# A change to a kernel

A Trainium2 kernel in Tile. Each change is traced through the code before it is run; then its result is given, and at the end why.

## The inputs

From the reference program:

~~~python
D_MODEL = 1024
BATCH = 1
SEQ = 256
DEPTH = 2
N_MIXERS = 2
N_RET = (DEPTH + 1) // 2
N_LRU = DEPTH // 2
RET_HEADS = D_MODEL // 256
RET_DK = 256
RET_DV = 2 * RET_DK
RET_QK_W = RET_HEADS * RET_DK
RET_V_W = RET_HEADS * RET_DV
RET_CHUNK = 128
ROPE_BASE = 10000.0
LRU_WIDTH = 1536
LRU_BLOCK = 256
LRU_BLOCKS = LRU_WIDTH // LRU_BLOCK
LRU_CONV = 4
LRU_C = 8.0
D_FF = ((8 * D_MODEL // 3 + 255) // 256) * 256
NORM_EPS = 1e-6
DEPTH_2 = 1
GRID_W = 64
CTX_LEN = 256
D_MIX = D_MODEL
HEAD_DIM = 64
RW_W = D_MIX // 4
RW_H = RW_W // HEAD_DIM
RW_DH = HEAD_DIM
RW_LW = 64
RW_LA = 64
RW_LG = 128
NA_W = D_MIX // 2
NA_H = NA_W // HEAD_DIM
NA_KR = 8
NA_KC = 16
SC_W = D_MIX - RW_W - NA_W
SC_K = 3
PEER_H = 8
PEER_NKEYS = 128
PEER_N = PEER_NKEYS * PEER_NKEYS
PEER_DQ = 256
PEER_TOPK = 16
PEER_CHUNK = 128
GN_EPS = 64e-5
NEG_INF = -1e30
IN_SPLITS = (RW_W, RW_W, RW_W, 2 * RW_LW, 2 * RW_LA, RW_LG, NA_W, NA_W, NA_W, SC_W, SC_W, SC_W)
D_IN = sum(IN_SPLITS)
def setup_inputs(seed=0):
    out = dict(first_inputs(seed))
    for name, value in second_inputs(seed + 1).items():
        if name != "x":
            out[name + "_2"] = value
    return out
def setup_inputs(seed=0):
    import zlib
    import numpy as np
    out = dict(_drawn_inputs(seed))
    spreads = {}
    factors = {'lru_gate_b': 8.0,
     'ctx_2': 4.643,
     'ada_b_2': 5.884,
     'norm1_g_2': 8.0,
     'norm2_g_2': 22.01,
     'rw_w_up_2': 64.0,
     'rw_a0_2': 200.0,
     'rw_a_up_2': 37.682,
     'rw_k_k_2': 200.0,
     'rw_k_a_2': 200.0,
     'rw_lnx_g_2': 200.0,
     'na_rpb_2': 200.0,
     'peer_q_w_2': 2.994,
     'peer_sub_keys_2': 3.002,
     'peer_u_2': 3.339,
     'peer_v_2': 2.968,
     'final_g_2': 22.529,
     'c_ctx_2': 2.94,
     'rw_w0_2': 8.0}
    for name, (base, spread) in spreads.items():
        noise = np.random.default_rng([zlib.crc32(name.encode()), seed]).standard_normal(out[name].shape)
        drawn = base * np.exp(spread * noise) if base else spread * noise
        out[name] = jnp.asarray(drawn.astype(out[name].dtype))
    for name, factor in factors.items():
        out[name] = (out[name] * factor).astype(out[name].dtype)
    return out
~~~

## The kernel

This version passes the check below. Parts that the changes do not touch are left out, as marked.

~~~python
import numpy as np
from contextlib import ExitStack
import concourse.bass as bass
import concourse.tile as tile
from concourse import mybir
F32 = mybir.dt.float32
F32R = mybir.dt.float32r
BF = mybir.dt.bfloat16
I32 = mybir.dt.int32
U32 = mybir.dt.uint32
AF = mybir.ActivationFunctionType
OP = mybir.AluOpType
AX = mybir.AxisListType
PSUM = bass.MemoryType.PSUM
# ... lines 15 to 29 left out
def layout(inp):
# ... lines 31 to 33 left out
    o["ctx"] = g["ctx_2"][0]
# ... lines 35 to 57 left out
    for n, s in zip("r k v w a g q K V b c x".split(), (256, 256, 256, 128, 128, 128, 512, 512, 512, 256, 256, 256)):
# ... lines 59 to 81 left out
    for name, a in [("conv_w", cols(g["lru_conv_w"][0])), ("conv_b", cols(g["lru_conv_b"][0])),
# ... lines 83 to 88 left out
        p.append(a)
# ... lines 90 to 120 left out
class Weights:
# ... lines 122 to 133 left out
    def make(self, i):
# ... lines 135 to 138 left out
        pool = k.wpools[i % len(k.wpools)]
        hi = pool.tile([128, 1024], F32R, name="whi")
        lo = pool.tile([128, 1024], F32R, name="wlo")
        nc.scalar.activation(hi, st, AF.Copy)
        nc.vector.tensor_tensor(lo, st, hi.bitcast(F32), OP.subtract)
        self.tiles[i] = (hi, lo)
class Kernel:
    def __init__(self, tc, I, out, dbg=None):
        self.tc, self.nc, self.I, self.out, self.dbg = tc, tc.nc, I, out, dbg or {}
# ... lines 148 to 153 stand in the diff
    def rsqrt(self, src, scale, eps, n=1):
        nc, sm = self.nc, self.sm
        v = sm.tile([128, n], F32, name="nv")
        h = sm.tile([128, n], F32, name="nh")
        y = sm.tile([128, n], F32, name="ny")
        a = sm.tile([128, n], F32, name="na")
        i = sm.tile([128, n], I32, name="ni")
        nc.vector.tensor_scalar(v, src, scale, eps, OP.mult, OP.add)
        nc.vector.tensor_scalar(h, v, -0.5, None, OP.mult)
        nc.vector.tensor_scalar(i, v.bitcast(I32), 1, None, OP.logical_shift_right)
        nc.vector.tensor_scalar(y.bitcast(I32), i, -1.0, float(0x5f3759df), OP.mult, OP.add)
        for _ in range(3):
            if n == 1:
                nc.vector.scalar_tensor_tensor(a, y, y, h, OP.mult, OP.mult)
            else:
                nc.vector.tensor_tensor(a, y, y, OP.mult)
                nc.vector.tensor_tensor(a, a, h, OP.mult)
            nc.vector.scalar_tensor_tensor(y, a, 1.5, y, OP.add, OP.mult)
        return y
    def rstd(self, parts):
        nc = self.nc
        ss = self.sm.tile([128, 2], F32, name="ss")
        for i, p in enumerate(parts):
            j = self.wk.tile([128, 512], BF, name="junk")
            nc.scalar.activation(j, p, AF.Square, accum_out=ss[:, i:i + 1])
        s1 = self.sm.tile([128, 1], F32, name="s1")
        nc.vector.tensor_tensor(s1, ss[:, 0:1], ss[:, 1:2], OP.add)
        return self.rsqrt(s1, 1.0 / D, EPS)
    def halves(self, x):
        return [x[:, 0:512], x[:, 512:1024]]
    def transpose4(self, src, n):
        pt = self.pt.tile([128, 4, 128], F32, name="pt")
        for j in range(n):
            self.nc.tensor.transpose(pt[:, j, :], src[:, j * 128:(j + 1) * 128], self.ident)
        return pt[:, :n, :]
    def split(self, src, hi, lo):
        self.nc.scalar.activation(hi, src, AF.Copy)
        self.nc.vector.tensor_tensor(lo, src, hi.bitcast(F32), OP.subtract)
    def mm3(self, out, xh, xl, wh, wl, first, last):
        mm = self.nc.tensor.matmul
        mm(out, xh, wh, start=first, stop=False)
        mm(out, xh, wl, start=False, stop=False)
        mm(out, xl, wh, start=False, stop=last)
    def grow(self, i):
# ... lines 198 to 200 left out
    def norm_T(self, t, g):
        nc = self.nc
        r = self.rstd(self.halves(self.x[t]))
        for h in range(2):
            s = slice(h * 512, h * 512 + 512)
            xn = self.wk.tile([128, 512], F32, name="T0")
# ... lines 207 to 209 left out
            self.split(p, self.xh[:, h * 4:h * 4 + 4, ts], self.xl[:, h * 4:h * 4 + 4, ts])
    def in_chunk(self, t, ps, q, ci, nb=512):
# ... lines 212 to 218 left out
    def out_chunk(self, t, i, n, ci, ah, al, done):
        wh, wl = self.W.get(ci)
        if i == 0:
            self.po[t] = [self.acc.tile([128, 512], F32, name="acc") for _ in range(2)]
        for h in range(2):
            s = slice(h * 512, h * 512 + 512)
            self.mm3(self.po[t][h], ah, al, wh[:, s], wl[:, s], i == 0, i == n - 1)
        if i == n - 1:
            done(t, self.po[t])
    def residual(self, g):
        def done(t, po):
            nc = self.nc
            r = self.rstd(po)
            for h in range(2):
                s = slice(h * 512, h * 512 + 512)
                m = self.wk.tile([128, 512], F32, name="T1")
                nc.vector.scalar_tensor_tensor(m, po[h], r, g[:, s], OP.mult, OP.mult)
# ... lines 236 to 250 left out
    def retention(self):
        nc, I, wk = self.nc, self.I, self.wk
        ci, co = self.W.add(I["w_ret_in"]), self.W.add(I["w_ret_out"])
        st = {}
        def in_step(t, i):
# ... lines 256 to 262 left out
            if q == 0:
                st[t] = self.acc.tile([128, 512], F32, name="acc")
# ... lines 265 to 267 left out
        def qk(t, h, ps):
            p = ps.rearrange("p (a b) -> p a b", b=128)
            a = wk.tile([128, 4, 128], F32, name="T1")
            b = wk.tile([128, 4, 128], F32, name="T2")
# ... lines 272 to 276 left out
            pt = self.transpose4(o.rearrange("p a b -> p (a b)"), 4)
            st["qk", t, h] = self.act.tile([128, 4, 128], F32, name="Q")
            nc.scalar.activation(st["qk", t, h], pt, AF.Copy)
        def val(t, h, ps):
            st["v", t, h] = self.act.tile([128, 512], F32, name="Q")
            nc.scalar.activation(st["v", t, h], ps, AF.Copy)
        def gate(t, h, ps):
            sg = wk.tile([128, 512], F32, name="T1")
            nc.scalar.activation(sg, ps, AF.Silu)
            sc = self.pt.tile([128, 4, 128], F32, name="pt")
# ... lines 287 to 290 left out
            pT = wk.tile([128, 2, 128], F32, name="T2")
            nc.vector.tensor_tensor(pT[:, :t + 1], sc[:, :t + 1], self.dec[:, h, 1 - t:2], OP.mult)
            po = self.acc.tile([128, 512], F32, name="acc")
            for j in range(t + 1):
                nc.tensor.matmul(po, pT[:, j, :], st["v", j, h], start=j == 0, stop=j == t)
            bs = self.sm.tile([128, 6], F32, name="bs")
            mv = self.sm.tile([128, 2], F32, name="mv")
            nc.vector.bn_stats(bs, po)
# ... lines 299 to 301 left out
            nc.vector.tensor_scalar(o, po, mv[:, 0:1], r, OP.subtract, OP.mult)
# ... lines 303 to 305 left out
            self.split(p, oh[:, 4 * h:4 * h + 4, :], ol[:, 4 * h:4 * h + 4, :])
# ... lines 307 to 311 left out
    def ffn(self, l):
        nc, I, wk = self.nc, self.I, self.wk
        ci, co = self.W.add(I[f"w_ffn_in{l}"]), self.W.add(I[f"w_ffn_out{l}"])
        st = {}
        def in_step(t, i):
# ... lines 317 to 322 left out
            if q == 0:
                st[t] = self.acc.tile([128, 512], F32, name="acc")
            self.in_chunk(t, st[t], q, ci[i])
            if q == 3:
                p = st.pop(t)
                s = wk.tile([128, 256], F32, name="T1")
                h = wk.tile([128, 256], F32, name="T2")
                nc.scalar.activation(s, p[:, :256], AF.Silu)
                nc.vector.tensor_tensor(h, s, p[:, 256:], OP.mult)
                pt = self.transpose4(h, 2)
                hh, hl = st["h", t]
                self.split(pt, hh[:, 2 * b:2 * b + 2, :], hl[:, 2 * b:2 * b + 2, :])
# ... lines 335 to 339 left out
    def lru_params(self):
# ... lines 341 to 343 left out
        m, e, s, s2, acc, rc = t("m"), t("e"), t("s"), t("s2"), t("acc"), t("rc")
# ... lines 345 to 351 left out
        nc.vector.memset(acc, 1.0 / 19)
        for n in (17, 15, 13, 11, 9, 7, 5, 3, 1):
            nc.vector.tensor_tensor(acc, acc, s2, OP.mult)
            nc.vector.tensor_scalar(acc, acc, 1.0 / n, None, OP.add)
        nc.vector.tensor_tensor(acc, acc, s, OP.mult)
        nc.vector.tensor_scalar(m, m, 0.0, None, OP.max)
        nc.vector.scalar_tensor_tensor(acc, acc, 2.0, m, OP.mult, OP.add)
        nc.vector.tensor_scalar(acc, acc, -8.0, None, OP.mult)
        self.sp8 = acc
    def rglru(self):
        nc, I, wk = self.nc, self.I, self.wk
# ... lines 363 to 366 left out
        def in_step(t, i):
# ... lines 368 to 375 left out
            if q == 0:
                st[t] = self.acc.tile([128, 512], F32, name="acc")
# ... lines 378 to 380 left out
        def y_block(t, b, ps):
            y = wk.tile([128, 512], F32, name="T1")
# ... lines 383 to 385 left out
            nc.scalar.activation(yt, p, AF.Copy)
        def u_block(t, b, ps):
            u0 = wk.tile([128, 512], F32, name="T1")
            nc.scalar.activation(u0, ps, AF.Copy)
            p = self.transpose4(u0, 4)
            cs = slice(4 * b, 4 * b + 4)
            u = wk.tile([128, 4, 131], F32, name="T2")
            nc.vector.tensor_copy(u[:, :, 0:3], tail[:, cs])
            nc.scalar.activation(u[:, :, 3:131], p, AF.Copy)
            if t == 0:
                nc.vector.tensor_copy(tail[:, cs], u[:, :, 128:131])
# ... lines 397 to 404 left out
            for n2 in range(2):
                n = 2 * b + n2
                gw = []
                for g in range(2):
                    w = self.gwp.tile([128, 512], F32, name="gw")
                    nc.sync.dma_start(w, I["gate_w"][n, g])
                    gw.append(w.rearrange("p (k j) -> p k j", k=2))
                pg = self.acc.tile([128, 512], F32, name="acc").rearrange("p (a t) -> p a t", a=4)
# ... lines 413 to 423 left out
            nc.vector.tensor_tensor(r, r, self.sp8[:, cs, None].to_broadcast([128, 4, 128]), OP.mult)
            nc.scalar.activation(a, r, AF.Exp)
            nc.scalar.activation(s, r, AF.Tanh)
# ... lines 427 to 432 left out
            h = wk.tile([128, 4, 128], F32, name="T1")
# ... lines 434 to 436 left out
            if t == 0:
                nc.vector.tensor_copy(hlast[:, cs], h[:, :, 127])
            nc.vector.tensor_tensor(h, h, st.pop(("y", t, b)), OP.mult)
            hh, hl = st["h", t]
            self.split(h, hh[:, cs], hl[:, cs])
# ... lines 442 to 446 left out
    def first_block(self, es):
        nc, I, tc = self.nc, self.I, self.tc
        P = lambda **k: es.enter_context(tc.tile_pool(**k))
        self.gp = P(name="gp", bufs=2)
        self.wk = P(name="wk", bufs=2)
        self.act = P(name="act", bufs=1)
        cp = P(name="c1", bufs=1)
        self.gwp = P(name="gwp", bufs=2)
# ... lines 455 to 465 left out
        stop = self.dbg.get("stop", 9)
# ... lines 467 to 476 left out
    def norm_mod(self, t, src, s, b):
        nc = self.nc
        r = self.rstd(self.halves(src))
        ts = slice(t * 128, t * 128 + 128)
        for h in range(2):
            xn = self.wk.tile([128, 512], F32, name="T0")
            nc.vector.tensor_scalar(xn, src[:, h * 512:h * 512 + 512], r, None, OP.mult)
            p = self.transpose4(xn, 4)
            y = self.wk.tile([128, 4, 128], F32, name="T1")
# ... lines 486 to 488 left out
            self.split(y, self.xh[:, h * 4:h * 4 + 4, ts], self.xl[:, h * 4:h * 4 + 4, ts])
    def modulation(self, pool):
# ... lines 491 to 497 left out
        for b in range(48):
            w = pool.tile([128, D], F32, name="adaw", bufs=3)
            nc.sync.dma_start(w, I["ada"][b])
            for i, m in enumerate((self.mod, self.modc)):
                if i == 0 or b < 16:
                    j = pool.tile([128, D], BF, name="adaj", bufs=2)
# ... lines 504 to 509 left out
        for i, (m, n, o) in enumerate(((self.mod, "n1", 8), (self.modc, "n1", 8), (self.mod, "n2", 32))):
            s = self.con.tile([128, 8], F32, name=f"sc{i}")
            nc.vector.scalar_tensor_tensor(s, m[:, o:o + 8], 1.0, self.par(n, 0, 8), OP.add, OP.mult)
            self.sc.append(s)
    def mod_row(self, o, dst):
        nc = self.nc
        for h in range(2):
            ps = self.acc.tile([128, 512], F32, name="acc")
            for j in range(4):
                k = o + 4 * h + j
                nc.tensor.matmul(ps[:, j * 128:j * 128 + 128], self.mod[:, k:k + 1].to_broadcast([128, 128]), self.ident,
                                 start=True, stop=True)
            nc.scalar.activation(dst[:, h * 512:h * 512 + 512], ps, AF.Copy)
    def stationary_blocks(self, chunks, evac):
        nc = self.nc
        for n, ci in enumerate(chunks):
            wh, wl = self.W.get(ci)
            ps = self.acc.tile([128, 512], F32, name="acc")[:, :256]
            for k in range(8):
                s = slice(k * 128, k * 128 + 128)
                self.mm3(ps, wh[:, s], wl[:, s], self.xh[:, k], self.xl[:, k], k == 0, k == 7)
            evac(n, ps)
    def rwkv(self, kt, vt, rt, lw, la, s0):
        nc, rw, I = self.nc, self.rw, self.I
        lat = rt is not None
        H64 = [slice(0, 64), slice(64, 128)]
        nt = 3 if lat else 2
        cht = rw.tile([128, 3, 2, 256], F32, name="cht")
        vv = rw.tile([128, 2, 2, 256], F32, name="vv")
        for t in range(2):
# ... lines 540 to 543 left out
            nc.vector.tensor_tensor(kk, kt[t], self.rows[:, 0:256], OP.mult)
# ... lines 545 to 549 left out
            for i, src in enumerate([kk, kt[t], rt[t] if lat else None][:nt]):
                p = self.transpose4(src, 2)
                nc.scalar.activation(cht[:, i, :, ts], p, AF.Copy)
            pv = self.acc.tile([128, 512], F32, name="acc")[:, :256]
            nc.tensor.matmul(pv, self.flip, vt[1 - t], start=True, stop=True)
            nc.scalar.activation(vv[:, t, 1], pv, AF.Copy)
            nc.scalar.activation(vv[:, t, 0], vt[t], AF.Copy)
# ... lines 557 to 561 left out
        for d in range(2):
            for i, src in enumerate((lw, la)):
                ps = self.acc.tile([128, 512], F32, name="acc").rearrange("p (a b) -> p a b", a=2)
                for hp in range(2):
                    nc.tensor.matmul(ps[:, hp, :], self.wup[H64[d], i * 256 + hp * 128:i * 256 + hp * 128 + 128],
                                     src[H64[d], :], start=True, stop=True)
# ... lines 568 to 584 left out
        rho = rw.tile([128, 2, 2, 256], F32, name="rho") if lat else None
        c8 = lambda x: x.rearrange("p h (c t) -> p h c t", c=8)
        for d in range(2):
# ... lines 588 to 599 left out
            if lat:
# ... lines 601 to 607 left out
        for t in range(2):
            for e in range(2):
                pa = self.acc.tile([128, 512], F32, name="acc")[:, :128].rearrange("p (j s) -> p j s", j=4)
                for j in range(4):
                    for c in range(4):
                        cs = slice(t * 128 + 32 * c, t * 128 + 32 * c + 32)
                        nc.tensor.matmul(pa[32 * c:32 * c + 32, j, :], al[H64[e], j // 2, j % 2, cs],
                                         be[H64[e], j // 2, j % 2, cs], start=True, stop=True)
                nc.scalar.activation(abc[:, t, 4 * e:4 * e + 4], pa, AF.Copy)
# ... lines 617 to 634 left out
        TT = rw.tile([128, 2, 8, 128], F32, name="TT")
# ... lines 636 to 640 left out
        for t in range(2):
            for src, dst in ((al, at), (be, bt), (ka, ktm)):
                pt = self.pt.tile([128, 4, 128], F32, name="pt")
                for j in range(4):
                    nc.tensor.transpose(pt[:, j], src[:, j // 2, j % 2, t * 128:t * 128 + 128], self.ident)
                nc.scalar.activation(dst[:, t], pt, AF.Copy)
        U = rw.tile([128, 2, 8, 64], F32, name="U")
        aM = rw.tile([128, 2, 4, 128], F32, name="cht")
        def masked(lhs, rhs, t, e, strict):
            ts = slice(t * 128, t * 128 + 128)
            pk = self.acc.tile([128, 512], F32, name="acc").rearrange("p (j t) -> p j t", j=4)
            for j in range(4):
                nc.tensor.matmul(pk[:, j], lhs[H64[e], j // 2, j % 2, ts], rhs[H64[e], j // 2, j % 2, ts], start=True, stop=True)
# ... lines 654 to 657 left out
        for t in range(2):
            pa = self.acc.tile([128, 512], F32, name="acc").rearrange("p (j t) -> p j t", j=4)
            for e in range(2):
                m = masked(ka, al, t, e, 1)
                p1 = self.acc.tile([128, 512], F32, name="acc")[:, :256].rearrange("p (j i) -> p j i", j=4)
# ... lines 663 to 665 left out
                nc.scalar.activation(m1, p1, AF.Copy)
                p2 = self.acc.tile([128, 512], F32, name="acc")[:, :256].rearrange("p (j i) -> p j i", j=4)
                for j in range(4):
                    nc.tensor.matmul(p2[:, j], TT[:, t, 4 * e + j], m1[:, j], start=True, stop=True)
                nc.scalar.activation(U[:, t, 4 * e:4 * e + 4], p2, AF.Copy)
                for j in range(4):
                    nc.tensor.matmul(pa[H64[e], j], at[:, t, j, e * 64:e * 64 + 64], TT[:, t, 4 * e + j], start=True, stop=True)
            nc.scalar.activation(aM[:, t], pa, AF.Copy)
        S = rw.tile([128, 9, 4, 64], F32, name="xs")
        if lat:
            nc.vector.tensor_copy(S[:, 0], s0)
        else:
            nc.vector.memset(S[:, 0], 0.0)
        for k in range(8):
            t, c = divmod(k, 4)
            cs = slice(32 * c, 32 * c + 32)
            pu = self.pu.tile([128, 2, 512], F32, name="pu")
            for e in range(2):
                for j in range(4):
                    nc.tensor.matmul(pu[cs, e, j * 64:j * 64 + 64], aM[H64[e], t, j, cs], S[H64[e], k, j], start=True, stop=True)
            u4 = U[cs, t].rearrange("p (e j) i -> p e (j i)", e=2)
            nc.vector.tensor_tensor(u4, u4, pu[cs, :, :256], OP.add)
            wk = wc[:, :, k:k + 1].to_broadcast([128, 4, 64])
            sw = rw.tile([128, 4, 64], F32, name="sw")
            nc.vector.tensor_tensor(sw, S[:, k], wk, OP.mult)
            pS = self.acc.tile([128, 512], F32, name="acc")[:, :256].rearrange("p (j i) -> p j i", j=4)
            for e in range(2):
                for j in range(4):
                    nc.tensor.matmul(pS[H64[e], j], ktm[cs, t, j, e * 64:e * 64 + 64], vv[cs, t, j // 2, hcol(j, e)],
                                     start=j == 0, stop=False, skip_group_check=True)
            for e in range(2):
                for j in range(4):
                    nc.tensor.matmul(pS[H64[e], j], bt[cs, t, j, e * 64:e * 64 + 64], U[cs, t, 4 * e + j], start=False, stop=True,
                                     skip_group_check=True)
            nc.vector.tensor_tensor(S[:, k + 1], pS, wk, OP.mult)
            nc.vector.tensor_tensor(S[:, k + 1], S[:, k + 1], sw, OP.add)
        if not lat:
            nc.vector.tensor_copy(s0, S[:, 8])
            self.dump(s0, "s0")
            return
        yr = rw.tile([128, 2, 4, 64], F32, name="cht")
        y0 = rw.tile([128, 2, 4, 64], F32, name="TT")
        he = lambda x, e: x.rearrange("p (h e) i -> p h e i", e=2)[:, :, e]
        for t in range(2):
            for e in range(2):
                rk = masked(ka, rho, t, e, 0)
                rb = masked(be, rho, t, e, 0)
                py = self.acc.tile([128, 512], F32, name="acc")[:, :256].rearrange("p (j i) -> p j i", j=4)
                for j in range(4):
                    nc.tensor.matmul(py[:, j], rk[:, j], vv[:, t, j // 2, hcol(j, e)], start=j == 0, stop=False,
                                     skip_group_check=True)
                    nc.tensor.matmul(py[:, j], rb[:, j], U[:, t, 4 * e + j], start=False, stop=False, skip_group_check=True)
                    for c in range(4):
                        k = 4 * t + c
                        nc.tensor.matmul(py[32 * c:32 * c + 32, j], rho[H64[e], j // 2, j % 2, k * 32:k * 32 + 32],
                                         S[H64[e], k, j], start=False, stop=True, skip_group_check=True)
                nc.scalar.activation(he(y0[:, t], e), py[:, 0:2], AF.Copy)
                nc.scalar.activation(he(yr[:, t], e), py[:, 2:4], AF.Copy)
        for t in range(2):
            pf = self.acc.tile([128, 512], F32, name="acc")[:, :256]
            nc.tensor.matmul(pf, self.flip, yr[:, 1 - t].rearrange("p h i -> p (h i)"), start=True, stop=True)
            yf = y0[:, t].rearrange("p h i -> p (h i)")
            nc.vector.tensor_tensor(yf, yf, pf, OP.add)
            self.rwkv_out(t, y0[:, t], kt[t], vt[t], rt[t])
    def rwkv_out(self, t, y, k, v, r):
        nc, rw, sm = self.nc, self.rw, self.sm
        ts = slice(t * 128, t * 128 + 128)
        bs = sm.tile([128, 4, 6], F32, name="bs4")
        mv = sm.tile([128, 4, 2], F32, name="mv4")
        for h in range(4):
            nc.vector.bn_stats(bs[:, h], y[:, h])
            nc.vector.bn_aggr(mv[:, h], bs[:, h])
        rs = self.rsqrt(mv[:, :, 1], 1.0, 64e-5, 4)
        b4 = lambda x: x[:, :, None].to_broadcast([128, 4, 64])
        v4 = lambda x: x.rearrange("p (h c) -> p h c", h=4)
        nc.vector.tensor_tensor(y, y, mv[:, :, 0:1].to_broadcast([128, 4, 64]), OP.subtract)
        nc.vector.tensor_tensor(y, y, b4(rs), OP.mult)
        nc.vector.tensor_tensor(y, y, v4(self.rows[:, 512:768]), OP.mult)
        q = rw.tile([128, 256], F32, name="r0", bufs=2)
        nc.vector.tensor_tensor(q, r, k, OP.mult)
        nc.vector.tensor_tensor(q, q, self.rows[:, 256:512], OP.mult)
        bo = sm.tile([128, 4], F32, name="bo")
        nc.vector.tensor_reduce(bo, v4(q), AX.X, OP.add)
        nc.vector.tensor_tensor(v4(q), v4(v), b4(bo), OP.mult)
        yf = y.rearrange("p h c -> p (h c)")
        nc.vector.tensor_tensor(yf, yf, q, OP.add)
        pg = self.acc.tile([128, 512], F32, name="acc")[:, :256]
        nc.tensor.matmul(pg, self.sgT[:, ts], self.wup[:, 512:768], start=True, stop=True)
        nc.vector.tensor_tensor(yf, yf, pg, OP.mult)
        p = self.transpose4(yf, 2)
        self.split(p, self.xh[:, 0:2, ts], self.xl[:, 0:2, ts])
    def attention(self, pool):
        nc, I = self.nc, self.I
        for t in range(2):
            ts = slice(t * 128, t * 128 + 128)
            rs = self.sm.tile([128, 8], F32, name="ars")
            po = self.acc.tile([128, 512], F32, name="acc").rearrange("p (h i) -> p h i", h=8)
            for h in range(8):
                es_, hp = slice((h % 2) * 64, (h % 2) * 64 + 64), h // 2
                b = pool.tile([128, 256], F32, name="bias", bufs=2)
                nc.sync.dma_start(b, I["bias"][t, :, h * 256:h * 256 + 256])
                ps = self.acc.tile([128, 512], F32, name="acc")
                for i, kT in enumerate((self.KT, self.KcT)):
                    nc.tensor.matmul(ps[:, i * 256:i * 256 + 256], self.qT[es_, hp, ts], kT[es_, hp, :], start=True, stop=True)
                nc.vector.tensor_tensor(ps[:, 0:256], ps[:, 0:256], b, OP.add)
                mx = self.sm.tile([128, 1], F32, name="mx")
                nc.vector.tensor_reduce(mx, ps, AX.X, OP.max)
                nc.vector.tensor_scalar(mx, mx, -1.0, None, OP.mult)
                p = self.wk.tile([128, 512], F32, name="T0")
                sm = self.sm.tile([128, 1], F32, name="asum")
                nc.scalar.activation(p, ps, AF.Exp, bias=mx, accum_out=sm)
                nc.vector.reciprocal(rs[:, h:h + 1], sm)
                pt = self.transpose4(p, 4)
                pT = self.wk.tile([128, 4, 128], F32, name="T1")
                nc.scalar.activation(pT, pt, AF.Copy)
                for j, v in enumerate(self.V + self.Vc):
                    nc.tensor.matmul(po[:, h], pT[:, j], v[:, h * 64:h * 64 + 64], start=j == 0, stop=j == 3)
            y = self.wk.tile([128, 8, 64], F32, name="T2")
            nc.vector.tensor_tensor(y, po, rs[:, :, None].to_broadcast([128, 8, 64]), OP.mult)
            p = self.transpose4(y.rearrange("p h i -> p (h i)"), 4)
            self.split(p, self.xh[:, 2:6, ts], self.xl[:, 2:6, ts])
    def short_conv(self, pool):
        nc = self.nc
        z = self.bcx
        cx = self.rw.tile([128, 2, 258], F32, name="sy")
        nc.vector.memset(cx[:, :, 0:1], 0.0)
        nc.vector.memset(cx[:, :, 257:258], 0.0)
        nc.vector.tensor_tensor(cx[:, :, 1:257], z[:, 2:4], z[:, 4:6], OP.mult)
        o = self.rw.tile([128, 2, 256], F32, name="sx")
        for j in range(2):
            nc.vector.tensor_scalar(o[:, j], cx[:, j, 0:256], self.par("sc_w", j), None, OP.mult)
            for i in (1, 2):
                nc.vector.scalar_tensor_tensor(o[:, j], cx[:, j, i:i + 256], self.par("sc_w", 2 * i + j), o[:, j], OP.mult, OP.add)
        nc.vector.tensor_tensor(o, o, z[:, 0:2], OP.mult)
        self.split(o, self.xh[:, 6:8, :], self.xl[:, 6:8, :])
    def mixing(self):
        nc, I, tc = self.nc, self.I, self.tc
        with ExitStack() as es:
            P = lambda **k: es.enter_context(tc.tile_pool(**k))
            self.dram = P(name="dram", bufs=1, space=DRAM)
            self.rw = P(name="rw", bufs=1)
            self.wk = P(name="wk2", bufs=2)
            mp = P(name="mp", bufs=1)
            self.acc = P(name="acc2", bufs=4, space=PSUM)
            self.pt = P(name="pt2", bufs=2, space=PSUM)
            self.pu = P(name="pu", bufs=1, space=PSUM)
            self.rows = mp.tile([128, 768], F32, name="rows")
            nc.scalar.dma_start(self.rows, bcast(I["rows"]))
            self.wup = mp.tile([128, 768], F32, name="wup")
            nc.scalar.dma_start(self.wup, I["w_up"])
            self.mask = mp.tile([128, 2, 128], F32, name="mask")
            nc.scalar.dma_start(self.mask.rearrange("p a b -> p (a b)"), I["k_mask"])
            self.kscan = mp.tile([128, 8, 33], F32, name="kscan")
# ... lines 819 to 831 stand in the diff
                nc.sync.dma_start(xc, I["ctx"][t * 128:t * 128 + 128])
                self.norm_mod(t, xc, self.sc[1], self.modc[:, 0:8])
            def c_step(t, i):
                b, q = divmod(i, 4)
                if q == 0:
                    st[t] = self.acc.tile([128, 512], F32, name="acc")
                self.in_chunk(t, st[t], q, c1[i])
                if q == 3:
                    nc.scalar.activation((ckv, self.Vc)[b][t], st.pop(t), AF.Copy)
            self.step(8, c_step)
            self.flush(1)
            def c_evac(n, ps):
# ... lines 844 to 850 stand in the diff
            v = [mp.tile([128, 256], F32, name=f"v{t}") for t in range(2)]
            self.qT = mp.tile([128, 4, 256], F32, name="qT")
            self.KT = mp.tile([128, 4, 256], F32, name="KT")
            self.bcx = self.rw.tile([128, 6, 256], F32, name="cht")
            self.sgT = mp.tile([128, 256], F32, name="sgT")
            lw, la = [mp.tile([128, 256], F32, name=n) for n in ("lw", "la")]
            def l_step(t, i):
                if i == 0:
                    self.norm_mod(t, self.x[t], self.sc[0], self.mod[:, 0:8])
                b, q = divmod(i, 4)
                if q == 0:
                    st[t] = self.acc.tile([128, 512], F32, name="acc")
# ... lines 863 to 866 left out
                if i in (3, 7):
                    nc.scalar.activation((rk, self.V)[b][t], st.pop(t), AF.Copy)
                elif i == 9:
                    nc.scalar.activation(v[t], st.pop(t)[:, :256], AF.Copy)
            self.step(10, l_step)
            self.flush(2)
            def l_evac(n, ps):
                if n == 0:
                    nc.scalar.activation(lw, ps, AF.Tanh)
                elif n == 1:
                    nc.scalar.activation(la, ps, AF.Copy)
                elif n < 6:
                    nc.scalar.activation(self.qT[:, n - 2], ps, AF.Copy, scale=0.125)
                elif n < 10:
                    nc.scalar.activation(self.KT[:, n - 6], ps, AF.Copy)
                elif n == 10:
# ... lines 883 to 892 stand in the diff
        if name in self.dbg.get("dump", {}):
            self.nc.sync.dma_start(self.dbg["dump"][name], ap)
    def peer(self):
        nc, I, tc = self.nc, self.I, self.tc
        with ExitStack() as es:
            P = lambda **k: es.enter_context(tc.tile_pool(**k))
            self.acc = P(name="acc3", bufs=5, space=PSUM)
            self.pt = P(name="pt3", bufs=3, space=PSUM)
            gp = P(name="gp3", bufs=1)
            tk = P(name="tk", bufs=1)
            io = gp.tile([128, 128], F32, name="iota")
            nc.gpsimd.iota(io, pattern=[[1, 128]], base=0, channel_multiplier=0, allow_small_or_imprecise_dtypes=True)
            i1T, i2T, gT = [gp.tile([128, 256], F32, name=n) for n in ("i1T", "i2T", "gT")]
            wo, wq = self.W.add(I["w_out2"]), self.W.add(I["w_pq"])
            st = {}
            with ExitStack() as e1:
                we = e1.enter_context(tc.tile_pool(name="we3", bufs=4, side="right"))
# ... lines 910 to 915 stand in the diff
                for j in range(4):
                    nc.scalar.dma_start(sk[:, j], I["subk"][j])
                def done(t, po):
                    for h in range(2):
                        s = slice(h * 512, h * 512 + 512)
                        m = self.wk.tile([128, 512], F32, name="T1")
                        nc.vector.tensor_tensor(m, po[h], g1[:, s], OP.mult)
                        nc.vector.tensor_tensor(self.x[t][:, s], self.x[t][:, s], m, OP.add)
# ... lines 924 to 926 left out
                def q_step(t, i):
# ... lines 928 to 932 left out
                    if q == 0:
                        st[t] = self.acc.tile([128, 512], F32, name="acc")
                    self.in_chunk(t, st[t], q, wq[i])
                    if q == 3:
                        qs = self.wk.tile([128, 512], F32, name="T2")
                        nc.scalar.activation(qs, st.pop(t), AF.Copy)
                        p = self.transpose4(qs, 4)
                        qT = self.wk.tile([128, 4, 128], F32, name="T3")
                        nc.scalar.activation(qT, p, AF.Copy)
                        ps = self.pt.tile([128, 4, 128], F32, name="pt")
                        for j in range(4):
                            nc.tensor.matmul(ps[:, j], qT[:, j], sk[:, b, j * 128:j * 128 + 128], start=True, stop=True)
                        s = self.wk.tile([128, 4, 128], F32, name="T0")
                        nc.scalar.activation(s, ps, AF.Copy)
                        for j in range(4):
                            self.top16(st["v", t][:, 4 * b + j], st["i", t][:, 4 * b + j], s[:, j])
                self.step(8, o_step)
                self.step(16, q_step)
                self.flush(4)
                for t in range(2):
# ... lines 953 to 958 stand in the diff
            with ExitStack() as e2:
# ... lines 960 to 965 stand in the diff
                        ps = self.acc.tile([128, 512], F32, name="acc").rearrange("p (a t) -> p a t", a=2)
                    for k in range(8):
                        s = slice(k * 128, k * 128 + 128)
# ... lines 969 to 974 stand in the diff
                        t = 4 * t4 + j
                        o2 = oh.tile([128, 128], F32, name="o2")
                        o1 = oh.tile([128, 128], F32, name="o1")
                        nc.gpsimd.tensor_scalar(o2, io, i2T[:, t:t + 1], None, OP.is_equal)
                        nc.vector.tensor_scalar(o1, io, i1T[:, t:t + 1], gT[:, t:t + 1], OP.is_equal, OP.mult)
# ... lines 980 to 985 stand in the diff
                        b = slice(c % 8, c % 8 + 2)
                        hh, hl = self.xh[:, b], self.xl[:, b]
                        self.split(gA[:, c:c + 2], hh, hl)
                    vh, vl = self.W.get(cv[c])
                    for t in range(2):
                        ts = slice(t * 128, t * 128 + 128)
# ... lines 992 to 997 stand in the diff
            self.mod_row(40, g2)
            fg = fp.tile([128, D], F32, name="fg")
            nc.scalar.dma_start(fg, bcast(I["final_g"]))
            for t in range(2):
                for h in range(2):
                    s = slice(h * 512, h * 512 + 512)
                    m = self.wk.tile([128, 512], F32, name="T1")
                    nc.vector.tensor_tensor(m, po[t][h], g2[:, s], OP.mult)
# ... lines 1006 to 1017 left out
    def route(self, t, tk, v, ix, io, i1T, i2T, gT):
# ... lines 1019 to 1030 left out
        for i, (op, arg) in enumerate(((OP.logical_shift_right, 4), (OP.bitwise_and, 15))):
# ... lines 1032 to 1042 left out
            res.append(r)
# ... lines 1044 to 1050 left out
        for src, dst in zip(res + [e], (i1T, i2T, gT)):
            p = self.transpose4(src.rearrange("p a b -> p (a b)"), 1)
            nc.scalar.activation(dst[:, ts], p[:, 0], AF.Copy)
    def run(self):
        nc, I, tc = self.nc, self.I, self.tc
        with ExitStack() as es:
            P = lambda **k: es.enter_context(tc.tile_pool(**k))
            self.con = P(name="con", bufs=1)
            self.sm = P(name="sm", bufs=3)
            self.wst = P(name="wst", bufs=3)
            self.wp = P(name="wp", bufs=3)
# ... lines 1062 to 1072 left out
            start, stop = self.dbg.get("start", 0), self.dbg.get("stop", 9)
            if start == 0:
                with ExitStack() as e1:
                    p = lambda **k: e1.enter_context(tc.tile_pool(**k))
                    self.acc = p(name="acc", bufs=5, space=PSUM)
                    self.pt = p(name="pt", bufs=3, space=PSUM)
                    self.we = p(name="we", bufs=4, side="right")
                    self.wpools = [self.we, self.wp, self.we, self.wp, self.we, self.wp, self.we]
                    with ExitStack() as e2:
                        self.first_block(e2)
# ... lines 1083 to 1088 stand in the diff
            else:
                for t in range(2):
                    nc.sync.dma_start(self.out[t * 128:t * 128 + 128], self.x[t])
def body(tc, I, out, dbg=None):
    Kernel(tc, I, out, dbg).run()
def kernel(**inputs):
    import concourse.bacc as _bacc
    from concourse.bass_utils import run_bass_kernel_spmd as _run
    arrays = layout(inputs)
# ... lines 1098 to 1104 left out
~~~

## The check

Each version is built for the chip and then run in the instruction-level simulator with its race detector on. The run must end, and the outputs must be finite and agree with the reference within bounds. A version can fail by a data race, a semaphore race, a deadlock, NaN or inf, wrong values, a read of memory that it has not written, or a refusal by the build. The simulator fills memory that was never written with NaN and refuses most reads of bytes that still belong to an earlier tile. Tile gives a tile its slot at its first write; tiles of one tag take their slots in the order in which the code first writes them, while other ready work may be reordered; a deadlock over slots is found when the kernel is built.

## Change 1, to the kernel above

~~~diff
--- before.py
+++ after.py
@@ -148,6 +148,9 @@
         self.W = Weights(self, 2)
         self.po = {}
         self.steps = [[], []]
+    def mark(self, name):
+        if "marks" in self.dbg:
+            self.dbg["marks"].append((name, int(self.nc.get_next_instruction_name().split("-")[1])))
     def par(self, name, i=0, n=1):
         o, _ = PARAMS[name]
         return self.params[:, o + i:o + i + n]
@@ -819,13 +822,14 @@
             nc.scalar.dma_start(self.kscan.rearrange("p a b -> p (a b)"), I["k_scan"])
             self.flip = mp.tile([128, 128], F32, name="flip")
             nc.scalar.dma_start(self.flip, I["k_flip"])
-            ckv = [mp.tile([128, 512], F32, name=f"rk{t}") for t in range(2)]
+            ckv = [mp.tile([128, 512], F32, name=f"ckv{t}") for t in range(2)]
             self.Vc = [mp.tile([128, 512], F32, name=f"Vc{t}") for t in range(2)]
             self.KcT = mp.tile([128, 4, 256], F32, name="KcT")
             lw, la = [mp.tile([128, 256], F32, name=n) for n in ("lwc", "lac")]
             s0 = mp.tile([128, 4, 64], F32, name="s0")
             c1, c2 = self.W.add(I["w_c1"]), self.W.add(I["w_c2"])
             st = {}
+            self.mark("ctx in")
             xcs = self.rw.tile([128, 2, D], F32, name="TT")
             for t in range(2):
                 xc = xcs[:, t]
@@ -844,7 +848,7 @@
                 dst, f = ((lw, AF.Tanh), (la, AF.Copy))[n] if n < 2 else (self.KcT[:, n - 2], AF.Copy)
                 nc.scalar.activation(dst, ps, f)
             self.stationary_blocks(c2, c_evac)
-            self.rwkv([x[:, 0:256] for x in ckv], [x[:, 256:512] for x in ckv], None, lw, la, s0)
+            self.mark("lat in")
             l1, l2 = self.W.add(I["w_l1"]), self.W.add(I["w_l2"])
             rk = [mp.tile([128, 512], F32, name=f"rk{t}") for t in range(2)]
             self.V = [mp.tile([128, 512], F32, name=f"V{t}") for t in range(2)]
@@ -883,10 +887,17 @@
                     nc.scalar.activation(self.sgT, ps, AF.Sigmoid)
                 else:
                     nc.scalar.activation(self.bcx[:, n - 11], ps, AF.Copy)
-            self.stationary_blocks(l2, l_evac)
+            self.stationary_blocks(l2[:2], l_evac)
+            self.mark("ctx rwkv")
+            self.rwkv([x[:, 0:256] for x in ckv], [x[:, 256:512] for x in ckv], None, lw, la, s0)
+            self.mark("lat rwkv")
+            self.rwkv([x[:, 256:512] for x in rk], v, [x[:, 0:256] for x in rk], lw, la, s0)
+            self.mark("lat in2")
+            self.stationary_blocks(l2[2:], lambda n, ps: l_evac(n + 2, ps))
+            self.mark("conv")
             self.short_conv(mp)
+            self.mark("attn")
             self.attention(mp)
-            self.rwkv([x[:, 256:512] for x in rk], v, [x[:, 0:256] for x in rk], lw, la, s0)
             self.dump(self.xh.bitcast(F32), "yh")
             self.dump(self.xl.bitcast(F32), "yl")
     def dump(self, ap, name):
@@ -910,6 +921,7 @@
                 self.wpools = [we, self.wp, we, self.wp, we, self.wp, we]
                 self.wk = e1.enter_context(tc.tile_pool(name="wk3", bufs=2))
                 qp = e1.enter_context(tc.tile_pool(name="qp", bufs=1))
+                self.mark("out2+pq")
                 g1 = qp.tile([128, D], F32, name="g1")
                 self.mod_row(16, g1)
                 sk = qp.tile([128, 4, 512], F32, name="sk")
@@ -953,6 +965,7 @@
                     self.dump(self.x[t], f"xl{t}")
                     self.dump(st["v", t], f"tv{t}")
                 self.dump(self.xh.bitcast(F32), "hl2")
+            self.mark("route")
             self.wpools = [self.wp]
             for t in range(2):
                 self.route(t, tk, st["v", t], st["i", t], io, i1T, i2T, gT)
@@ -960,6 +973,7 @@
                 gA = e2.enter_context(tc.tile_pool(name="gA", bufs=1, side="right")).tile([128, 128, 256], F32, name="gA")
                 oh = e2.enter_context(tc.tile_pool(name="oh", bufs=2))
                 cu, cv = self.W.add(I["peer_u"]), self.W.add(I["peer_v"])
+                self.mark("u")
                 for c in range(128):
                     wh, wl = self.W.get(cu[c])
                     if c % 2 == 0:
@@ -969,6 +983,7 @@
                         self.mm3(ps[:, c % 2], wh[:, s], wl[:, s], self.xh[:, k], self.xl[:, k], k == 0, k == 7)
                     if c % 2:
                         nc.scalar.activation(gA[:, c - 1:c + 1], ps, AF.Gelu_apprx_tanh)
+                self.mark("G")
                 for t4 in range(64):
                     pg = self.acc.tile([128, 512], F32, name="acc").rearrange("p (j c) -> p j c", j=4)
                     for j in range(4):
@@ -980,6 +995,7 @@
                         nc.tensor.matmul(pg[:, j], o2, o1, start=True, stop=True)
                     gv = gA[:, :, 4 * t4:4 * t4 + 4].rearrange("p c j -> p j c")
                     nc.vector.tensor_tensor(gv, gv, pg, OP.mult)
+                self.mark("v")
                 po = [[self.acc.tile([128, 512], F32, name="acc") for _ in range(2)] for _ in range(2)]
                 for c in range(128):
                     if c % 2 == 0:
@@ -992,6 +1008,7 @@
                         for h in range(2):
                             s = slice(h * 512, h * 512 + 512)
                             self.mm3(po[t][h], hh[:, c % 2, ts], hl[:, c % 2, ts], vh[:, s], vl[:, s], c == 0, c == 127)
+            self.mark("final")
             self.wk = P(name="wk4", bufs=2)
             fp = P(name="fp", bufs=1)
             g2 = fp.tile([128, D], F32, name="g2")
@@ -1083,6 +1100,7 @@
             if stop >= 5:
                 self.wpools = [self.wp]
                 with tc.tile_pool(name="modp", bufs=1) as mp:
+                    self.mark("mods")
                     self.modulation(mp)
                 self.mixing()
                 self.peer()
~~~

### Trace

1. The diff, hunk by hunk.
- Hunk 1 adds `mark`, which acts only if `"marks" in self.dbg`.
- Hunk 2 renames the context tiles `ckv` from tags `rk0`, `rk1` to `ckv0`, `ckv1` in pool `mp` (`bufs=1`), each [128, 512] F32. It adds one `mark`.
- Hunk 3 removes the context `rwkv` call from after `c_evac`.
- Hunk 4 splits `l2` into `l2[:2]` and `l2[2:]`. The new order is `l2[:2]`, context `rwkv`, latent `rwkv`, `l2[2:]`, `short_conv`, `attention`. It touches `lw`, `la`, `s0`, `xh`, `xl`, `sgT`, `bcx` (tag `cht` in `rw`), `qT`, `KT` and the `acc` banks.
- The remaining hunks add `mark` calls only.

2. Does `mark` emit anything? `self.dbg` is `dbg or {}` and `body` has `dbg=None`. The call of `body` is left out. With the default the test is false and no instruction is added.

3. Renamed `ckv`. Before, `ckv` and `rk` shared one slot per tag, and the context `rwkv` finished with `ckv` before `l_step` wrote `rk`. Now `ckv` is read after `rk` is written, and the two have separate tags. `c_step` writes `(ckv, self.Vc)[b][t]` at i = 3 (b = 0) for t = 0 and 1, all 512 columns, before the moved call reads 0:256 and 256:512. No slot cycle arises here.

4. Space. The two new tags cost 2 × 512 × 4 = 4096 bytes per partition. Several tile shapes are left out, so the total cannot be formed. PSUM is 4 banks (`acc2`) + 2 banks (`pt2`, 2048 bytes each) + 2 banks (`pu`, 4096 bytes) = 8, unchanged.

5. The index shift. In `stationary_blocks(l2[:2], l_evac)`, n = 0 writes `lw` with Tanh and n = 1 writes `la`. The second call passes n + 2. There n = 0 gives 2 and `qT[:, 0]`, n = 4 gives 6 and `KT[:, 0]`, and n = 8 gives 10 and `sgT`. With `bcx` of 6 blocks the last is 16, `bcx[:, 5]`. The destinations match the old ones, and `W.get` still visits `l2` in ascending order.

6. Which `lw`, `la` does the context call receive? The first binding is `lw, la = [... for n in ("lwc", "lac")]`. The line `lw, la = [mp.tile([128, 256], F32, name=n) for n in ("lw", "la")]` rebinds both names before `l_step`. The moved call `self.rwkv(... ckv ..., None, lw, la, s0)` now stands after that line. It gets the latent tiles, which step 5 shows are written. The read is legal, but `lwc` and `lac` are never read, so `s0` is computed from the wrong decay inputs. This alone gives finite wrong values.

7. Who writes `sgT` before its first read? The only printed write is `nc.scalar.activation(self.sgT, ps, AF.Sigmoid)` at n == 10, which now lies in `l2[2:]`. The read is in `rwkv_out`: `nc.tensor.matmul(pg, self.sgT[:, ts], self.wup[:, 512:768], start=True, stop=True)`. The context call leaves at `if not lat: ... return` and never reaches it. The latent call ends with `for t in range(2): ... self.rwkv_out(t, ...)`. At t = 0 it reads `sgT[:, 0:128]`, and at t = 1 it reads `sgT[:, 128:256]`. Both come in code order before `stationary_blocks(l2[2:], ...)`. The tag `sgT` has no earlier printed tile. Dependencies follow the traced order, so the Sigmoid write becomes a write after a read.

8. Could a schedule put the write first anyway? Follow the data. `pg` multiplies `yf`, then `transpose4(yf, 2)`, then `self.split(p, self.xh[:, 0:2, ts], self.xl[:, 0:2, ts])`. Block 10 runs `mm3(ps, ..., self.xh[:, k], self.xl[:, k], ...)` for k = 0..7, and k = 0 and 1 read what that split wrote. So the Sigmoid depends on the matmul that reads `sgT`, and the read is first on every schedule. The tile has had no first write, hence no data under that name. The bytes are either never written or still belong to a tile of an earlier pool. That is a read of unwritten memory.

9. The overwrite of `xh`. Blocks 2..16 need the normalised latent input that `norm_mod` put in `xh[:, 0:8]`. Before the change all of `l2` ran ahead of any mixer output. Now `rwkv_out` replaces `xh[:, 0:2]` and `xl[:, 0:2]` first, for both t. Every block of `qT`, `KT`, `sgT` and `bcx` contracts 256 of its 1024 rows against mixer output. This fault comes later than step 8, and it would carry any NaN from `pg` into the output.

10. Does tag `cht` deadlock? In `rw`, tag `cht` has one slot. `self.bcx` is declared early with `name="cht"`, but takes its slot at its first write. The first writes in code order are context `cht`, context `aM`, latent `cht`, latent `aM`, `yr`, and then `bcx` at n = 11. `yr` is last read by `matmul(pf, self.flip, yr[:, 1 - t]...)` at t = 1, which needs nothing from `bcx`. `bcx` is read by `short_conv`, and no `cht` tile follows. The chain runs forward only.

11. Other `rw` tags. For `TT` the order is `xcs`, context `TT`, latent `TT`, `y0`, as before. `xcs` is released after the context `norm_mod`. The last printed read of latent `TT` is in the `aM` loop, ahead of the first write of `y0`. Tags `sx` and `sy` of `short_conv` are now written after both `rwkv` calls. The `rwkv` lines that may share those tags are left out. For `s0`, `tensor_copy(s0, S[:, 8])` precedes `tensor_copy(S[:, 0], s0)` in code order, so Tile orders the pair.

12. `acc2` slots. `flush(2)` comes before `l2[:2]`, and the printed `l_step` pops `st[t]` at i = 3, 7 and 9. No accumulator is held across the `rwkv` calls. Each `ps` of `stationary_blocks` is evacuated in its own trip. Weight tiles prefetched for `l2[2:]` wait across `rwkv`, which has no printed `W.get`, so it asks for no `wp` slot. `attention` reads `qT` and `KT` after `l2[2:]` writes them, and `V`, `Vc`, `KcT` earlier still. The kernel has no hand-written semaphores, and the moved calls keep the waits Tile generates.

13. Weighing. Three faults follow from printed lines. The swapped `lw`, `la` (step 6) happen earliest but are silent until the final comparison. The read of `sgT` before any write (steps 7 and 8) is certain on every schedule and is met during the run. The overwritten `xh` (step 9) lies behind it. Two other outcomes are possible but not shown. The build could refuse the 4096 extra bytes, or a tile read before it has a slot. The unwritten bytes could also surface only as NaN in the output. The forecast is failure at the `pg` matmul of `rwkv_out` for t = 0, as a read of memory not yet written.

Verdict before the run: it reads memory that it has not written, or goes out of bounds (chance of passing: 1 in 100).

### Result

The version read memory that it had not written, or went out of bounds.

~~~text
RuntimeError: Attempt to read data for sbuf tensor sgT_7135 (id: 1422) accessed memory that's potentially conflicting with
  - wlo_6254 (line 141, 
~~~

## Trying a fix

Step 7 found it: `sgT_7135` (id 1422) is the `sgT` operand of `pg`, read before block 10 writes it. `wlo_6254`, line 141, is the weight tile whose bytes conflict; the message is cut there. Steps 6 and 9 name related ordering slips, mended too by deferring `rwkv_out` and keeping `lwc`, `lac`.

~~~diff
--- before.py
+++ after.py
@@ -730,5 +730,5 @@
             yf = y0[:, t].rearrange("p h i -> p (h i)")
             nc.vector.tensor_tensor(yf, yf, pf, OP.add)
-            self.rwkv_out(t, y0[:, t], kt[t], vt[t], rt[t])
+        return y0
     def rwkv_out(self, t, y, k, v, r):
         nc, rw, sm = self.nc, self.rw, self.sm
@@ -826,5 +826,5 @@
             self.Vc = [mp.tile([128, 512], F32, name=f"Vc{t}") for t in range(2)]
             self.KcT = mp.tile([128, 4, 256], F32, name="KcT")
-            lw, la = [mp.tile([128, 256], F32, name=n) for n in ("lwc", "lac")]
+            lw, la = lwc, lac = [mp.tile([128, 256], F32, name=n) for n in ("lwc", "lac")]
             s0 = mp.tile([128, 4, 64], F32, name="s0")
             c1, c2 = self.W.add(I["w_c1"]), self.W.add(I["w_c2"])
@@ -890,9 +890,11 @@
             self.stationary_blocks(l2[:2], l_evac)
             self.mark("ctx rwkv")
-            self.rwkv([x[:, 0:256] for x in ckv], [x[:, 256:512] for x in ckv], None, lw, la, s0)
+            self.rwkv([x[:, 0:256] for x in ckv], [x[:, 256:512] for x in ckv], None, lwc, lac, s0)
             self.mark("lat rwkv")
-            self.rwkv([x[:, 256:512] for x in rk], v, [x[:, 0:256] for x in rk], lw, la, s0)
+            y0 = self.rwkv([x[:, 256:512] for x in rk], v, [x[:, 0:256] for x in rk], lw, la, s0)
             self.mark("lat in2")
             self.stationary_blocks(l2[2:], lambda n, ps: l_evac(n + 2, ps))
+            for t in range(2):
+                self.rwkv_out(t, y0[:, t], rk[t][:, 256:512], v[t], rk[t][:, 0:256])
             self.mark("conv")
             self.short_conv(mp)
~~~

All of `l2` now reads the normalised input before `rwkv_out` replaces `xh[:, 0:2]`, and `sgT` is written before `pg` reads it. The context call gets `lwc` and `lac`. No tile is added. `y0` keeps slot `TT` longer, but no later printed tile asks for it, and `bcx` waits only for `yr`. The remaining risk lies in left-out lines and in a value fault hidden so far, so a pass is likely. Chance of passing: 90 in 100.

The patched version passed the check.

The pass, not repeated on a chip, confirms that the deferred `rwkv_out` cures the refused read with the latent scan still ahead of `l2[2:]`. The outputs now agree, but no run tested the `lwc`, `lac` hunk alone. Given up is the early place of `rwkv_out`, with its gating and `xh[:, 0:2]` write. By the printed code, calling it after `self.attention(mp)` would be another place. The forecast's risk in left-out lines did not show.

## Why change 1 failed

The deciding rule comes from the check: memory must be written before it is read, and Tile's ordering follows the traced order, so it cannot supply a write that the code places after the read. Before the change all of `l2` ran ahead of the latent `rwkv`, which kept the Sigmoid write ahead of the gate matmul.

The same order protected `xh[:, 0:2]`, an input that every block of `l2[2:]` still needs. The names `lw`, `la` follow a rule of Python: a call receives what a name is bound to when the call runs, and the context call used to run before the second binding.

By the code a chip would be harmed too (not run): the matmul would take stale bytes as the gate, and `pg` multiplies `yf`.

The trace in hindsight. Steps 7 and 8 decided it, and both hold: the read of `sgT` precedes its only printed write, and the dependency through `xh` fixes that order.

The message settles step 8's alternative: the bytes conflicted with an earlier tile, `wlo`. The kernel was built and ran, so the 4096 added bytes fit, no slot cycle exists, and the read was refused rather than surfacing as NaN.

Step 2 rested on the unprinted call of `body`, step 5 inferred the last block from the shape of `bcx`, and steps 10 to 12 rested in part on unprinted lines of `rwkv`, `l_step` and `flush`. The failing run stopped before the outputs were compared, so it shows neither the fault of step 6 nor that of step 9; the patched version has neither.

To carry over. When a call is moved ahead of part of a producer loop, list every tile the call reads or overwrites, including those in helpers it invokes at its end, and check that each read still has its write earlier in the traced order. Check that no later part of the loop still needs what the call overwrites, and which binding each argument name holds at the new position.
